# A change to a kernel

A Trainium2 kernel in Tile for eight cores. Each change is traced through the code before it is run; then its result is given, and at the end why.

## The inputs

From the reference program:

~~~python
D_MODEL = 1024
BATCH = 1
SEQ = 512
DEPTH = 2
N_MEM = 256
RMS_EPS = 1e-6
N_SUBNORMS = 6
ML_HEADS = 4
ML_QK_DIM = D_MODEL // 2 // ML_HEADS
ML_V_DIM = D_MODEL // ML_HEADS
ML_CHUNK = 64
ML_GATE_CAP = 15.0
ML_IN_WIDTH = 2 * ML_HEADS * ML_QK_DIM + 2 * D_MODEL + 2 * ML_HEADS
SB_HEADS = 16
SB_HEAD_DIM = D_MODEL // SB_HEADS
SB_BLOCK = 128
XA_HEADS = 4
XA_HEAD_DIM = D_MODEL // XA_HEADS
D_FF = -(-8 * D_MODEL // (3 * 256)) * 256
N_ML_LAYERS = (DEPTH + 1) // 2
N_SB_LAYERS = DEPTH // 2
kernel_name = "hybrid_mlstm_stickbreak_memxattn_trunk"
_drawn_inputs = setup_float32
def setup_float32(seed: int = 0) -> dict:
    key = jax.random.key(0)
    ks = jax.random.split(key, 16)
    def w(k, shape, fan_in):
        return jax.random.normal(k, shape, jnp.float32) * (fan_in ** -0.5)
    x = jax.random.normal(ks[0], (BATCH, SEQ, D_MODEL), jnp.float32)
    mem = jax.random.normal(ks[1], (BATCH, N_MEM, D_MODEL), jnp.float32)
    mem_norm_gain = 1.0 + 0.02 * jax.random.normal(ks[2], (D_MODEL,), jnp.float32)
    norm_gains = 1.0 + 0.02 * jax.random.normal(ks[3], (DEPTH, N_SUBNORMS, D_MODEL), jnp.float32)
    ml_w_in = w(ks[4], (N_ML_LAYERS, D_MODEL, ML_IN_WIDTH), D_MODEL)
    kb1, kb2 = jax.random.split(ks[5])
    b_in = 0.01 * jax.random.normal(kb1, (N_ML_LAYERS, ML_HEADS), jnp.float32)
    b_f = jnp.linspace(3.0, 6.0, ML_HEADS)[None, :] + 0.01 * jax.random.normal(kb2, (N_ML_LAYERS, ML_HEADS), jnp.float32)
    ml_b_gate = jnp.concatenate([b_in, b_f], axis=-1)
    ml_head_gain = 1.0 + 0.02 * jax.random.normal(ks[6], (N_ML_LAYERS, D_MODEL), jnp.float32)
    ml_w_out = w(ks[7], (N_ML_LAYERS, D_MODEL, D_MODEL), D_MODEL)
    sb_w_qkv = w(ks[8], (N_SB_LAYERS, D_MODEL, 3 * D_MODEL), D_MODEL)
    sb_w_out = w(ks[9], (N_SB_LAYERS, D_MODEL, D_MODEL), D_MODEL)
    xa_w_q = w(ks[10], (DEPTH, D_MODEL, D_MODEL), D_MODEL)
    xa_w_kv = w(ks[11], (DEPTH, D_MODEL, 2 * D_MODEL), D_MODEL)
    xa_w_o = w(ks[12], (DEPTH, D_MODEL, D_MODEL), D_MODEL)
    ffn_w_gate_up = w(ks[13], (DEPTH, D_MODEL, 2 * D_FF), D_MODEL)
    ffn_w_down = w(ks[14], (DEPTH, D_FF, D_MODEL), D_FF)
    return {"x": x, "mem": mem, "mem_norm_gain": mem_norm_gain, "norm_gains": norm_gains,
            "ml_w_in": ml_w_in, "ml_b_gate": ml_b_gate, "ml_head_gain": ml_head_gain, "ml_w_out": ml_w_out,
            "sb_w_qkv": sb_w_qkv, "sb_w_out": sb_w_out,
            "xa_w_q": xa_w_q, "xa_w_kv": xa_w_kv, "xa_w_o": xa_w_o,
            "ffn_w_gate_up": ffn_w_gate_up, "ffn_w_down": ffn_w_down}
def setup_float32(seed=0):
    import zlib
    import numpy as np
    out = dict(_drawn_inputs(seed))
    spreads = {}
    factors = {}
    for name, (base, spread) in spreads.items():
        noise = np.random.default_rng([zlib.crc32(name.encode()), seed]).standard_normal(out[name].shape)
        drawn = base * np.exp(spread * noise) if base else spread * noise
        out[name] = __import__('jax').numpy.asarray(drawn.astype(out[name].dtype))
    for name, factor in factors.items():
        out[name] = (out[name] * factor).astype(out[name].dtype)
    return out
def setup_inputs():
    return {k: jnp.asarray(v).astype(jnp.bfloat16) for k, v in setup_float32(0).items()}
~~~

## The kernel

This version passes the check below. Parts that the changes do not touch are left out, as marked.

~~~python
from concourse import mybir
import concourse.bass as bass
BF = mybir.dt.bfloat16
F32 = mybir.dt.float32
AF = mybir.ActivationFunctionType
ALU = mybir.AluOpType
AX = mybir.AxisListType
G8 = [list(range(8))]
EPS = 1e-6
NEG = -1.0e30
CAP = 5.0e14
LNEXP = "natural_log_exp_and_others"
EXPTANH = "exp_and_others"
H4 = ("core_a", "core_b")
ALL = ("core_a", "core_b", "hbm")
def input_shard_spec():
    return {
        "mem": (None, "hbm", None),
        "xa_w_q": (None, None, H4),
        "xa_w_o": (None, H4, None),
        "ffn_w_down": (None, ALL, None),
        "ml_head_gain": (None, ALL),
    }
def kernel(tc, ins, outs):
    nc = tc.nc
    with (
        tc.sbuf_pool(name="const", bufs=1) as cp,
        tc.sbuf_pool(name="wt", bufs=1) as wp,
        tc.sbuf_pool(name="act", bufs=1) as ap,
        tc.psum_pool(name="ps", bufs=8) as pp,
    ):
        with tc.manual_schedule():
            body(tc, nc, ins, outs, cp, wp, ap, pp)
def body(tc, nc, ins, outs, cp, wp, ap, pp):
    uid = [0]
    gate = [None]
    def load(out, in_):
        d = nc.sync.dma_start(out=out, in_=in_)
        if gate[0] is not None:
            tc.add_manual_dep(
                d.ins,
                gate[0].ins.name,
                mybir.DependencyInfo(mybir.DependencyClass.Sync, mybir.DependencyReason.DATA),
                reason="load after",
            )
            gate[0] = None
        return d
    def ps(shape, dt=F32):
        uid[0] += 1
        return pp.tile(shape, dt, name=f"ps{uid[0]}", tag="ps")
    def sb(shape, dt=BF, name="t", tag=None, bufs=None, pool=None):
        uid[0] += 1
        kw = {}
        if tag is not None:
            kw["tag"] = tag
        if bufs is not None:
            kw["bufs"] = bufs
        return (pool or ap).tile(shape, dt, name=f"{name}{uid[0]}", **kw)
    V, S, T, G = nc.vector, nc.scalar, nc.tensor, nc.gpsimd
# ... lines 60 to 68 left out
    vh = vpid // 2
    def run(*gens):
        for g in gens:
            for _ in g:
                pass
    def kview(a):
        return a.rearrange("(k p) n -> p k n", p=128)
# ... lines 76 to 91 left out
    def load_xa(l):
        w = sb([128, 8, 768], BF, "wxa", pool=wp, tag="A", bufs=1)
        load(out=w[:, :, 0:256], in_=kview(ins["xa_w_kv"][l][:, bass.ds(hid * 256, 256)]))
        load(out=w[:, :, 256:512], in_=kview(ins["xa_w_q"][l]))
        load(out=w[:, :, 512:768], in_=kview(ins["xa_w_kv"][l][:, bass.ds(hid * 256 + 1024, 256)]))
        wo = sb([128, 2, 1024], BF, "wxo", pool=wp, tag="wxo", bufs=2)
        load(out=wo[:], in_=ins["xa_w_o"][l].rearrange("(d p) n -> p d n", p=128))
        wxa.append((w, wo))
    def load_out(name):
        w = sb([128, 8, 1024], BF, "wout", pool=wp, tag="wout", bufs=1)
        yield w
        for q in range(4):
            load(out=w[:, 2 * q : 2 * q + 2, :], in_=kview(ins[name][0])[:, 2 * q : 2 * q + 2, :])
            yield
    ffw = []
    def load_gu(l):
        wgu = sb([128, 8, 704], BF, "wgu", pool=wp, tag="wgu", bufs=1)
        g = ins["ffn_w_gate_up"][l]
        ffw.append([wgu, None])
        for kk in range(2):
            for c in range(2):
                load(
                    out=wgu[:, 4 * kk : 4 * kk + 4, 352 * c : 352 * c + 352],
                    in_=kview(g[512 * kk : 512 * kk + 512, bass.ds(pid * 352 + 2816 * c, 352)]),
                )
                yield
    def load_dn(l):
        wdn = sb([128, 3, 1024], BF, "wdn", pool=wp, tag="wdn", bufs=1)
        d = ins["ffn_w_down"][l]
        load(out=wdn[:, 0:2, :], in_=kview(d[0:256, :]))
        load(out=wdn[0:96, 2, :], in_=d[256:352, :])
        ffw[l][1] = wdn
# ... lines 124 to 129 left out
    gu0 = load_gu(0)
    next(gu0)
    next(gu0)
    def load_sb():
        wsb = sb([128, 8, 384], BF, "wsb", pool=wp, tag="win")
        for j in range(3):
            load(out=wsb[:, :, 128 * j : 128 * j + 128], in_=kview(ins["sb_w_qkv"][0][:, bass.ds(pid * 128 + 1024 * j, 128)]))
        return wsb
    def tri(dt, cmp, base, pat, cm, fill, init, name):
        t = sb([128, 128], dt, name, pool=cp)
        G.memset(t[:], init)
        G.affine_select(out=t[:], in_=t[:], compare_op=cmp, fill=fill, base=base, pattern=[[pat, 128]], channel_multiplier=cm)
        return t
    def const(shape, dt, v, name):
        t = sb(shape, dt, name, pool=cp)
        V.memset(t[:], v)
        return t
# ... lines 147 to 170 left out
    o1024 = const([128, 128], BF, 1.0 / 1024, "o1024")
    ones = const([128, 128], BF, 1.0, "ones")
    o256 = const([128, 128], BF, 1.0 / 256, "o256")
    nones = const([128, 128], BF, -1.0, "nones")
    def act(out, in_, f, scale=1.0, bias=None, accum=None):
        kw = {}
        if accum is not None:
            kw["accum_out"] = accum
        return S.activation(out, in_, f, bias=(zc[: in_.shape[0], :] if bias is None else bias), scale=scale, **kw)
    def rstd_of(out, ss, scale):
        tmp = sb(list(out.shape), F32, "lnv", tag=f"lnv{'_'.join(map(str, out.shape))}", bufs=2)
        act(tmp[:], ss, AF.Ln, scale=scale, bias=epsc[: out.shape[0], :])
        act(out, tmp[:], AF.Exp, scale=-0.5)
    mm = T.matmul
    def warm(n):
        if n <= 0:
            return
        p = ps([128, 512])
        for _ in range(n):
            mm(p[:], lhsT=ident[:], rhs=ident[:].unsqueeze(1).broadcast_to([128, 4, 128]), start=True, stop=True)
    def s8(t):
        return t.rearrange("p (s f) -> p s f", s=8)
    def fl(t):
        return t.rearrange("p a b c -> p a (b c)")
    def coll(*dsts):
        return tc.collective(replica_groups=G8, shared_outs=list(dsts), sems=len(dsts))
    def a2a(cc, i, dst, src):
        inc = cc.remote_dma_broadcast_einops(dst, src, remote_sem=cc.sems[i], rearrange="R p S f -> S p R f")
        cc.wait_inc(cc.sems[i], inc, acquire=[dst])
    def ag(cc, i, dst, src):
        inc = cc.remote_dma_broadcast_einops(dst, src, remote_sem=cc.sems[i], repeat="R p f -> S p R f")
        cc.wait_inc(cc.sems[i], inc, acquire=[dst])
    warm(4)
    ssx = sb([128, 4], F32, "ssx")
# ... lines 205 to 209 left out
    GT = sb([128, 96], F32, "GT", pool=cp)
    V.tensor_copy(GT[:], gps[:])
    G2 = sb([128, 9], F32, "G2", pool=cp)
    def gain(l, i):
        return GT[:, (l * 6 + i) * 8 : (l * 6 + i) * 8 + 8]
    def gb(l, i, n, k0=0, nk=8):
        return gain(l, i)[:, k0 : k0 + nk].unsqueeze(2).broadcast_to([128, nk, n])
    for i in range(4):
# ... lines 218 to 235 left out
    for i in range(4):
# ... lines 237 to 240 left out
        V.scalar_tensor_tensor(gall[:, i, 0:1], vp[:, bass.ds(vh + 128, 1)], rs, bsel[:, 0:1], ALU.mult, ALU.add)
        V.scalar_tensor_tensor(gall[:, i, 1:2], vp[:, bass.ds(vh + 132, 1)], rs, bsel[:, 1:2], ALU.mult, ALU.add)
        S.mul(Vt[:, i, :], vp[:, 0:128], rs)
    qT = sb([128, 512], BF, "qT", tag="c512", bufs=4)
    kT = sb([128, 512], BF, "kT", tag="c512", bufs=4)
    og = sb([128, 512], BF, "og", tag="c512", bufs=4)
    def proj(c0):
        p = ps([128, 512])
        for k in range(8):
            mm(p[:], lhsT=wml[:, k, c0 : c0 + 128], rhs=hT[:, k, :], start=(k == 0), stop=(k == 7))
        return p
    memT = sb([128, 8, 128], BF, "memT", pool=cp)
    def mem_T(hf):
        tp = ps([128, 4, 128], BF)
        for k in range(4):
            T.transpose(tp[:, k, :], memn[:, 512 * hf + 128 * k : 512 * hf + 128 * k + 128], ident[:])
        V.tensor_tensor(
            memT[:, 4 * hf : 4 * hf + 4, :], tp[:], G2[:, 4 * hf : 4 * hf + 4].unsqueeze(2).broadcast_to([128, 4, 128]), ALU.mult
        )
    AB = {}
    def xa_kv(l, c0):
        w = wxa[l][0]
        t = sb([128, 2, 128], BF, "kvT", tag="kvT", bufs=2)
        p = ps([128, 2, 128])
        for d in range(2):
            for k in range(8):
                mm(p[:, d, :], lhsT=w[:, k, c0 + 128 * d : c0 + 128 * d + 128], rhs=memT[:, k, :], start=(k == 0), stop=(k == 7))
        return p, t
    def xa_A(l):
        w = wxa[l][0]
        kp, KT = xa_kv(l, 0)
        tps = []
        for d in range(2):
            tp = ps([128, 1024], BF)
            for k in range(8):
                T.transpose(tp[:, 128 * k : 128 * k + 128], w[:, k, 256 + 128 * d : 384 + 128 * d], ident[:])
            tps.append(tp)
        yield
        wqT = sb([128, 2, 1024], BF, "wqT", tag="wqT", bufs=1)
        V.tensor_scalar(KT[:], kp[:], 1.0 / 16, None, ALU.mult)
        for d in range(2):
            V.tensor_copy(wqT[:, d, 0:512], tps[d][:, 0:512])
            S.copy(wqT[:, d, 512:1024], tps[d][:, 512:1024])
        yield
        Aloc = sb([128, 8, 128], BF, "Aloc", tag="Aloc", bufs=1)
        AB["A", l] = Aloc
        pa = []
        for hf in range(2):
            p = ps([128, 4, 128])
            for k in range(4):
                for d in range(2):
                    mm(p[:, k, :], lhsT=wqT[:, d, 512 * hf + 128 * k : 512 * hf + 128 * k + 128], rhs=KT[:, d, :], start=(d == 0), stop=(d == 1))
            pa.append(p)
        yield
        for hf in range(2):
            if hf:
                yield
            V.tensor_tensor(
                Aloc[:, 4 * hf : 4 * hf + 4, :], pa[hf][:], gain(l, 2)[:, 4 * hf : 4 * hf + 4].unsqueeze(2).broadcast_to([128, 4, 128]), ALU.mult
            )
        yield
    def xa_B(l):
        wo = wxa[l][1]
        vp, VT = xa_kv(l, 512)
        yield
        V.tensor_copy(VT[:], vp[:])
        yield
        Bloc = sb([128, 1024], BF, "Bloc", tag="Bloc", bufs=1)
        AB["B", l] = Bloc
        pb = []
        for hf in range(2):
            p = ps([128, 512])
            for d in range(2):
                mm(p[:], lhsT=VT[:, d, :], rhs=wo[:, d, 512 * hf : 512 * hf + 512], start=(d == 0), stop=(d == 1))
            pb.append(p)
            yield
        V.tensor_copy(Bloc[:, 0:512], pb[0][:])
        yield
        AB["Bi", l] = S.copy(Bloc[:, 512:1024], pb[1][:])
        yield
    def xa_bufs(l):
        AB["AA", l] = sb([128, 8, 1024], BF, "Aall", pool=wp, tag="Aall", bufs=1)
        AB["BB", l] = sb([128, 8, 1024], BF, "Ball", pool=wp, tag="Ball", bufs=1)
    def send_B(cc, i, l, hf):
        ag(cc, i, AB["BB", l][:, :, 512 * hf : 512 * hf + 512], AB["B", l][:, 512 * hf : 512 * hf + 512])
    def send_A(cc, i, l, hf):
        ag(cc, i, AB["AA", l][:, :, 512 * hf : 512 * hf + 512], AB["A", l][:, 4 * hf : 4 * hf + 4, :].rearrange("p k m -> p (k m)"))
    GGs = {}
    def gg(l, i, l2, i2):
        if (l, i) not in GGs:
            t = sb([128, 8], F32, "gg", pool=cp)
            V.tensor_tensor(t[:], gain(l, i), gain(l2, i2), ALU.mult)
            GGs[l, i] = t
        return GGs[l, i]
    def bc8(t, f0, nf):
        return t[:, f0 : f0 + nf].unsqueeze(2).broadcast_to([128, nf, 64])
    PIECES = ((0, 4), (4, 2), (6, 2))
    class Post:
        def __init__(self, xT, l, i, nxt=None):
            self.xT, self.l, self.i, self.nxt = xT, l, i, nxt
            self.p = ps([128, 64])
            self.yg = sb([128, 8, 64], BF, "yg", tag="yg", bufs=1)
            self.g = gain(l, i)
            self.pend = []
            self.pi = []
            self.n = 0
            if nxt is not None:
                self.G = gg(l, i, *nxt)
                self.xg = sb([128, 8, 64], BF, "xg", tag="xg", bufs=1)
                V.tensor_tensor(self.xg[:], xT[:], gb(*nxt, 64), ALU.mult)
                self.ygg = sb([128, 8, 64], BF, "ygg", tag="ygg", bufs=1)
        def piece(self, y, f0, nf):
            sq = sb([128, nf, 64], BF, "sq", tag=f"sq{nf}", bufs=1 if nf == 4 else 2)
            self.pi.append(act(sq[:], y, AF.Square))
            c = slice(f0, f0 + nf)
            if self.nxt is not None:
                V.tensor_tensor(self.ygg[:, c, :], y, bc8(self.G, f0, nf), ALU.mult)
            V.tensor_tensor(self.yg[:, c, :], y, bc8(self.g, f0, nf), ALU.mult)
            self.pend.append((sq, nf))
        def stats(self):
            for sq, nf in self.pend:
                for k in range(nf):
                    mm(self.p[:], lhsT=o1024[:], rhs=sq[:, k, :], start=(self.n == 0), stop=(self.n == 7))
                    self.n += 1
            self.pend = []
        def end(self, wm=0, parts=((0, 4), (4, 4))):
            if self.nxt is not None:
                parts = HP
            self.stats()
            warm(wm)
            r = sb([128, 64], BF, "rr", tag="rr", bufs=2)
            rstd_of(r[:], self.p[:], 1.0)
            def rb(n):
                return r[:].unsqueeze(1).broadcast_to([128, n, 64])
            self.h = None
            if self.nxt is not None:
                self.h = sb([128, 8, 64], BF, "hl", tag="hl", bufs=1)
                t = sb([128, 8, 64], BF, "tt", tag="tt", bufs=2)
                def tt(f0, nf):
                    V.tensor_tensor(t[:, f0 : f0 + nf, :], self.ygg[:, f0 : f0 + nf, :], rb(nf), ALU.mult)
                tt(*parts[0])
                tt(*parts[1])
                for n, (f0, nf) in enumerate(parts):
                    if n == 2:
                        tt(f0, nf)
                    self.hi = V.tensor_tensor(self.h[:, f0 : f0 + nf, :], self.xg[:, f0 : f0 + nf, :], t[:, f0 : f0 + nf, :], ALU.add)
                parts = ((0, 8),)
            xn = sb([128, 8, 64], BF, "xT", tag="xT", bufs=2)
            t = sb([128, 8, 64], BF, "tt", tag="tt", bufs=2)
            for f0, nf in parts:
                V.tensor_tensor(t[:, f0 : f0 + nf, :], self.yg[:, f0 : f0 + nf, :], rb(nf), ALU.mult)
            for f0, nf in parts:
                V.tensor_tensor(xn[:, f0 : f0 + nf, :], self.xT[:, f0 : f0 + nf, :], t[:, f0 : f0 + nf, :], ALU.add)
            self.x = xn
            return xn
    def gemm64(w, rhs, po):
        for n, (f0, nf) in enumerate(PIECES):
            y = ps([128, nf, 64])
            for f in range(nf):
                F = f0 + f
                for m, r in enumerate((0, 1, 4, 5, 2, 3, 6, 7)):
                    mm(y[:, f, :], lhsT=w[:, r, 128 * F : 128 * F + 128], rhs=rhs(r), start=(m == 0), stop=(m == 7))
            if n:
                po.stats()
            po.piece(y[:], f0, nf)
    HP = ((0, 2), (2, 2), (4, 4))
    def gather(po, l, i, fill=None):
        xT = po.x
        h01 = sb([128, 2, 8, 2, 64], BF, "hg", tag="hg", bufs=2)
        h2 = sb([128, 8, 4, 64], BF, "hg", tag="hg", bufs=2)
        hg = [h01[:, 0], h01[:, 1], h2[:]]
        rg = sb([128, 8, 64], BF, "rg", tag="rg", bufs=1)
        with coll(*[fl(t) for t in hg], rg[:]) as cc:
            for q, (k0, nk) in enumerate(HP):
                ag(cc, q, fl(hg[q]), po.h[:, k0 : k0 + nk, :].rearrange("p k t -> p (k t)"))
            sq = sb([128, 8, 64], BF, "sqx", tag="sqx", bufs=1)
            V.tensor_tensor(sq[:], xT[:], xT[:], ALU.mult)
            p = ps([128, 64])
            for k in range(8):
                mm(p[:], lhsT=o1024[:], rhs=sq[:, k, :], start=(k == 0), stop=(k == 7))
            r = sb([128, 64], BF, "rr", tag="rr", bufs=2)
            rstd_of(r[:], p[:], 1.0)
            ag(cc, 3, rg[:], r[:])
            if fill is not None:
                fill()
        def hk(k):
            q = 0 if k < 2 else 1 if k < 4 else 2
            return hg[q][:, :, k - HP[q][0], :]
        return hk, rg
    def xattn(xT, l):
        A, B = AB["AA", l], AB["BB", l]
        sq = sb([128, 8, 64], BF, "sqx", tag="sqx", bufs=1)
        V.tensor_tensor(sq[:], xT[:], xT[:], ALU.mult)
        sps = []
        for h in range(2):
            sp = ps([128, 256])
            for k in range(8):
                for hf in range(2):
                    mm(
                        sp[64 * hf : 64 * hf + 64, :],
                        lhsT=xT[:, k, :],
                        rhs=A[:, 4 * hf + 2 * h : 4 * hf + 2 * h + 2, 128 * k : 128 * k + 128],
                        start=(k == 0),
                        stop=(k == 7),
                        tile_position=(0, 64 * hf),
                    )
            sps.append(sp)
            if h == 0:
                st = ps([128, 2])
                for hf in range(2):
                    for k in range(8):
                        mm(st[64 * hf : 64 * hf + 64, 0:1], lhsT=sq[:, k, :], rhs=o1024[:, 0:1], start=(k == 0), stop=(k == 7), tile_position=(0, 64 * hf))
                r = sb([128, 1], F32, "xr", tag="xr", bufs=2)
                rstd_of(r[:], st[:, 0:1], 1.0)
        PT = sb([128, 4, 128], BF, "PT", tag="PT", bufs=1)
        Ps, dgs = [], []
        for h in range(2):
            sp = sps[h]
            mx = sb([128, 1], F32, "mx", tag="mx", bufs=2)
            V.tensor_reduce(mx[:], sp[:], AX.X, ALU.max, negate=True)
            V.tensor_scalar(mx[:], mx[:], r[:], None, ALU.mult)
            P = sb([128, 256], BF, "P", tag="P", bufs=2)
            sm = sb([128, 1], F32, "sm", tag="sm", bufs=2)
            act(P[:], sp[:], AF.Exp, scale=r[:], bias=mx[:], accum=sm[:])
            Ps.append((P, sm))
        for h in range(2):
            P, sm = Ps[h]
            rc = sb([128, 1], F32, "rc", tag="rc", bufs=2)
            dg = sb([128, 128], BF, "dg", tag="dg", bufs=2)
            V.reciprocal(rc[:], sm[:])
            V.tensor_scalar(dg[:], ident[:], rc[:], None, ALU.mult)
            dgs.append(dg)
        warm(4)
        tps = []
        for h in range(2):
            tp = ps([128, 2, 128])
            for c in range(2):
                mm(tp[:, c, :], lhsT=Ps[h][0][:, 128 * c : 128 * c + 128], rhs=dgs[h][:], start=True, stop=True)
            if h == 0:
                S.copy(PT[:, 0:2, :], tp[:])
            else:
                V.tensor_copy(PT[:, 2:4, :], tp[:])
        po = Post(xT, l, 3, (l, 4))
        gemm64(B, lambda R: PT[:, R % 4, 64 * (R // 4) : 64 * (R // 4) + 64], po)
        po.end(6)
        return po
    def ffn(po0, l, tail=None, loads=None, nxt=None):
        hk, rg = gather(po0, l, 4)
        po = Post(po0.x, l, 5, nxt)
        S.preload_act_table_set(EXPTANH)
        wgu, wdn = ffw[l]
        aT = sb([128, 3, 512], BF, "aT", tag="aT", bufs=1)
        rgf = rg[:].rearrange("p s t -> p (s t)")
        GU = []
        def gu(i, p, c0, k0, nk=4):
            n = 128 if i < 2 else 96
            for k in range(k0, k0 + nk):
                mm(p[0:n, :], lhsT=wgu[:, k, c0 + 128 * i : c0 + 128 * i + n], rhs=hk(k), start=(k == 0), stop=(k == 7))
        for i in range(3):
            n = 128 if i < 2 else 96
            gp, up = ps([128, 512]), ps([128, 512])
            if i == 0:
                for k0, nk in HP:
                    gu(i, gp, 0, k0, nk)
                    gu(i, up, 352, k0, nk)
            else:
                gu(i, gp, 0, 0)
                gu(i, gp, 0, 4)
                gu(i, up, 352, 0)
                gu(i, up, 352, 4)
            gs = sb([128, 512], BF, "gs", tag="gs", bufs=2)
            gsi = V.tensor_tensor(gs[0:n, :], gp[0:n, :], rgf[0:n, :], ALU.mult)
            if i == 0 and loads is not None:
                loads(gsi)
            th = sb([128, 512], BF, "th", tag="thb", bufs=2)
            act(th[0:n, :], gs[0:n, :], AF.Tanh, scale=0.5)
            g1 = sb([128, 512], BF, "g1", tag="g1", bufs=2)
            V.tensor_tensor(g1[0:n, :], gs[0:n, :], rgf[0:n, :], ALU.mult)
            g2 = sb([128, 512], BF, "g2", tag="g2", bufs=2)
            V.scalar_tensor_tensor(g2[0:n, :], th[0:n, :], 1.0, g1[0:n, :], ALU.add, ALU.mult)
            V.scalar_tensor_tensor(aT[0:n, i, :], up[0:n, :], 0.5, g2[0:n, :], ALU.mult, ALU.mult)
        S.preload_act_table_set(LNEXP)
        PF = ((0, 2), (2, 2), (4, 2), (6, 1), (7, 1))
        rcvs = [sb([128, 8, nf, 64], BF, "frcv", tag=f"frcv{nf}", bufs=nf + 1) for _, nf in PF]
        pd = [ps([128, 512]) for _ in range(3)]
        for F in range(3):
            for i in range(2):
                mm(pd[F][:], lhsT=wdn[:, i, 128 * F : 128 * F + 128], rhs=aT[:, i, :], start=(i == 0), stop=False)
        with coll(*[fl(t[:]) for t in rcvs]) as cc:
            for q, (f0, nf) in enumerate(PF):
                snd = sb([128, 8, nf, 64], BF, "fsnd", tag="fsnd" if q == 2 else f"fsnd{nf}", bufs=1 if q == 2 else 2)
                for f in range(nf):
                    F = f0 + f
                    if F < 3:
                        p = pd[F]
                    else:
                        p = ps([128, 512])
                        for i in range(2):
                            mm(p[:], lhsT=wdn[:, i, 128 * F : 128 * F + 128], rhs=aT[:, i, :], start=(i == 0), stop=False)
                    mm(p[:], lhsT=wdn[0:96, 2, 128 * F : 128 * F + 128], rhs=aT[0:96, 2, :], start=False, stop=True)
                    V.tensor_copy(snd[:, 0:4, f, :], s8(p[:])[:, 0:4, :])
                    S.copy(snd[:, 4:8, f, :], s8(p[:])[:, 4:8, :])
                a2a(cc, q, fl(rcvs[q][:]), fl(snd[:]))
        for q, (f0, nf) in enumerate(PF):
            y = ps([128, nf, 64])
            for R in range(8):
                mm(y[:], lhsT=ident[:], rhs=rcvs[q][:, R, :, :], start=(R == 0), stop=(R == 7))
            po.piece(y[:], f0, nf)
        po.stats()
        if tail is not None:
            tail(po)
        po.end(0, ((0, 2), (2, 2), (4, 2), (6, 2)))
        return po
    def finish(xT):
        fo = sb([64, 4, 8, 256], BF, "fo", pool=wp, tag="wout", bufs=1)
        dst = outs[0][0].rearrange("(r t) d -> t r d", t=64)
        with coll(*[fo[:, q, :, :] for q in range(4)]) as cc:
            for q in range(4):
                fp = ps([64, 256], BF)
                for k in range(2):
                    T.transpose(fp[:, 128 * k : 128 * k + 128], xT[:, 2 * q + k, :], ident[:])
                fin = sb([64, 256], BF, "fin", tag="fin", bufs=4)
                if q % 2 == 0:
                    V.tensor_copy(fin[:], fp[:])
                else:
                    S.copy(fin[:], fp[:])
                ag(cc, q, fo[:, q, :, :], fin[:])
        for q in range(4):
            (sync if q % 2 == 0 else nc.scalar).dma_start(out=dst[:, :, 256 * q : 256 * q + 256], in_=fo[:, q, :, :])
    V.tensor_scalar(gall[:], gall[:], 600.0, None, ALU.min)
    ge = sb([128, 4, 2], F32, "ge")
    act(ge[:], gall[:], AF.Exp, scale=2.0 / 15)
    V.tensor_scalar(ge[:], ge[:], 1.0, None, ALU.add)
    rc = sb([128, 4, 2], F32, "rcg")
    V.reciprocal(rc[:], ge[:])
    ef = sb([128, 4], F32, "ef")
    act(ef[:], rc[:, :, 1], AF.Exp, scale=30.0, bias=n15[:])
    ig = sb([128, 4], F32, "ig")
    V.tensor_scalar(ig[:], rc[:, :, 0], -30.0, 15.0, ALU.mult, ALU.add)
    lfn = sb([128, 4], F32, "lfn")
    act(lfn[:], ef[:], AF.Ln, bias=onec[:])
    rbp = ps([128, 512])
    for i in range(4):
        mm(rbp[:, 128 * i : 128 * i + 128], lhsT=rsb[:, i : i + 1].broadcast_to([128, 128]), rhs=ident[:], start=True, stop=True)
    rb = sb([128, 512], BF, "rb", tag="c512", bufs=4)
    S.copy(rb[:], rbp[:])
    memn = sb([128, 1024], BF, "memn", tag="Bloc", bufs=1)
    ssm = sb([128, 1], F32, "ssm")
    junk = sb([128, 1024], BF, "junk", tag="junk", bufs=1)
    act(junk[:], memt[:], AF.Square, accum=ssm[:])
    rsm = sb([128, 1], F32, "rsm")
    rstd_of(rsm[:], ssm[:], 1.0 / 1024)
    kp = proj(264)
    V.tensor_copy(kT[:], kp[:])
# ... lines 595 to 598 left out
    mm(cf[:, 3:4], lhsT=onesf[:], rhs=lfn[:, 0:1], start=False, stop=True)
    V.tensor_tensor(asw[:, :, 0], ig[:], cf[:], ALU.add)
    V.tensor_copy(asw[:, :, 32], cf[:])
    V.tensor_scalar(memn[:], memt[:], rsm[:], None, ALU.mult)
    qp = ps([128, 512])
    def qproj(a, b):
        for k in range(a, b):
            mm(qp[:], lhsT=wml[:, k, 136:264], rhs=hT[:, k, :], start=(k == 0), stop=(k == 7))
# ... lines 607 to 610 left out
    V.tensor_tensor_scan(Rw[0:1, :], arow[0:1, :], zc[0:1, :].broadcast_to([1, 512]), 0.0, ALU.max, ALU.max)
    S.copy(Rw[32:33, :], arow[32:33, :])
    asb = sb([128, 4], F32, "asb")
    V.scalar_tensor_tensor(asb[:], lnx[:], -0.5, asw[:, :, 0], ALU.mult, ALU.add)
    gps2 = ps([128, 9], BF)
    T.transpose(gps2[:], grow2[:], ident[0:9, 0:9])
# ... lines 617 to 624 left out
    s2 = ps([128, 512])
    for j, (t, o) in enumerate(((s0, 0), (s1, 0), (s2, 0), (s2, 256))):
        w = 512 - 128 * j
        mm(t[:, o : o + w], lhsT=kT[:, 128 * j : 128 * j + 128], rhs=qT[:, 128 * j : 512], start=True, stop=True, skip_group_check=True)
        sps.append(t[:, o : o + w])
    Ds = [sb([128, 512 - 128 * j], BF, "DT", tag=f"w{512 - 128 * j}", bufs=4) for j in range(4)]
    for j in range(3):
        act(Ds[j][:, 128:], Mb[:, 128 * j + 128 : 512], AF.Exp, bias=asb[:, j : j + 1])
    mem_T(0)
    mem_T(1)
# ... lines 635 to 643 left out
    for j in range(4):
        w = 512 - 128 * j
        act(Ds[j][:, 0:128], Mb[:, 128 * j : 128 * j + 128], AF.Exp, bias=asb[:, j : j + 1])
        PTm.append(sb([128, w], BF, "PTm", tag=f"w{w}", bufs=4))
    def ptm(j):
        V.tensor_tensor(PTm[j][:], sps[j], Ds[j][:], ALU.mult)
# ... lines 650 to 655 left out
    ptm(3)
    oe = sb([128, 512], F32, "oe", tag="th", bufs=2)
    act(oe[:], oc[:], AF.Exp, scale=-1.0)
    act(oe[:], oe[:], AF.Ln, bias=onec[:])
    act(og[:], oe[:], AF.Exp, scale=-1.0)
    emb = sb([128, 512], BF, "emb", tag="c512", bufs=4)
    act(emb[:], nmb[:], AF.Exp)
    den = ps([128, 512])
    num = ps([128, 512])
    for t, L in ((den, lambda j: ones[:]), (num, lambda j: Vt[:, j, :])):
        for j in range(4):
            mm(t[:, 128 * j : 512], lhsT=L(j), rhs=PTm[j][:], start=(j == 0), stop=(j == 3))
    dab = sb([128, 512], BF, "dab", tag="c512", bufs=4)
    act(dab[:], den[:], AF.Abs)
    snd = sb([128, 8, 3, 64], BF, "msnd", tag="fsnd", bufs=1)
    V.tensor_copy(snd[:, :, 1, :], s8(num[:]))
    V.scalar_tensor_tensor(snd[:, :, 0, :], s8(num[:]), G2[:, 8:9], s8(og[:]), ALU.mult, ALU.mult)
    snl = V.scalar_tensor_tensor(snd[:, :, 2, :], s8(emb[:]), CAP, s8(dab[:]), ALU.min, ALU.max)
    xa_bufs(0)
    fA, fB = xa_A(0), xa_B(0)
    rcv = sb([128, 8, 3, 64], BF, "mrcv", tag="aT", bufs=1)
    xT = sb([128, 8, 64], BF, "xT", tag="xT", bufs=2)
    with coll(fl(rcv[:]), AB["AA", 0][:, :, 0:512], AB["AA", 0][:, :, 512:1024], AB["BB", 0][:, :, 0:512], AB["BB", 0][:, :, 512:1024]) as cc:
        a2a(cc, 0, fl(rcv[:]), fl(snd[:]))
        next(fA)
        next(fA)
        gate[0] = snl
        next(gu0)
        next(fA)
        zsq = sb([128, 4, 64], BF, "zsq")
        act(zsq[:], rcv[:, 0:8:2, 2, :], AF.Square, scale=EPS ** 0.5)
        usq = sb([128, 8, 64], BF, "usq", tag="sqx", bufs=1)
        V.tensor_tensor(usq[:], rcv[:, :, 1, :], rcv[:, :, 1, :], ALU.mult)
        next(fA)
        send_A(cc, 1, 0, 0)
        hs = ps([128, 4, 64])
        mm(hs[:], lhsT=ident[:], rhs=zsq[:], start=True, stop=False)
        mm(hs[:], lhsT=o256[:], rhs=usq[:, 0:8:2, :], start=False, stop=False)
        mm(hs[:], lhsT=o256[:], rhs=usq[:, 1:8:2, :], start=False, stop=True)
        lnh = sb([128, 4, 64], F32, "lnh")
        act(lnh[:], hs[:], AF.Ln)
        rh = sb([128, 4, 64], BF, "rh")
        act(rh[:], lnh[:], AF.Exp, scale=-0.5)
        next(fA)
        send_A(cc, 2, 0, 1)
        xT0p = ps([128, 512], BF)
        for k in range(8):
            T.transpose(xT0p[:, 64 * k : 64 * k + 64], xo[:, 128 * k : 128 * k + 128], ident[0:64, 0:64])
        next(fB)
        S.copy(xT[:], s8(xT0p[:]))
        hN = sb([128, 8, 64], BF, "hN", tag="hN", bufs=1)
        for e in range(2):
            V.tensor_tensor(hN[:, e:8:2, :], rcv[:, e:8:2, 0, :], rh[:], ALU.mult)
        next(fB)
        po = Post(xT, 0, 1)
        gemm64(wout0, lambda r: hN[:, r, :], po)
        next(fB)
        po.stats()
        next(fB)
        next(fB)
        send_B(cc, 3, 0, 0)
        x = po.end()
        next(fB)
        send_B(cc, 4, 0, 1)
        gate[0] = AB["Bi", 0]
        run(gu0)
    po = xattn(x, 0)
    fA, fB = xa_A(1), xa_B(1)
    def loads0(first):
        gate[0] = first
        w = load_sb()
        load_xa(1)
        late.append(w)
    def loads1(po):
        gate[0] = po.pi[2]
        for _ in range(3):
            next(gu1)
    gu1 = load_gu(1)
    def fill1(po):
        loads1(po)
        next(fA)
    late = []
    wo1 = load_out("sb_w_out")
    wout1 = next(wo1)
    gate[0] = po.pi[0]
    load_dn(0)
    next(wo1)
    next(wo1)
    po = ffn(po, 0, fill1, loads0, (1, 0))
    wsb = late[0]
    hk, rg = gather(po, 1, 0, lambda: next(fA))
    po = Post(po.x, 1, 1)
    xa_bufs(1)
    S.preload_act_table(AF.Softplus)
    rgf = rg[:].rearrange("p s t -> p (s t)")
    qs = sb([128, 512], BF, "qs", tag="c512", bufs=4)
    ks = sb([128, 512], BF, "ks", tag="c512", bufs=4)
    vs = sb([128, 4, 128], BF, "vs")
    qk = [ps([128, 512]), ps([128, 512])]
    for k0, nk in HP:
        for c in range(2):
            for k in range(k0, k0 + nk):
                qk1 = mm(qk[c][:], lhsT=wsb[:, k, 128 * c : 128 * c + 128], rhs=hk(k), start=(k == 0), stop=(k == 7))
        if k0 == 0:
            gate[0] = qk1
            run(wo1)
            run(gu1)
            load_dn(1)
    rcol = ps([128, 4])
    for i in range(4):
        mm(rcol[:, i : i + 1], lhsT=rgf[0:1, 128 * i : 128 * i + 128], rhs=prowb[:, 0:1], start=True, stop=True)
    V.scalar_tensor_tensor(qs[:], qk[0][:], 0.125, rgf, ALU.mult, ALU.mult)
    for e in (256, 0):
        V.tensor_tensor(ks[:, e : e + 256], qk[1][:, e : e + 256], rgf[:, e : e + 256], ALU.mult)
    rcs = sb([128, 4], F32, "rcs")
    V.tensor_copy(rcs[:], rcol[:])
    def vproj(i):
        p = ps([128, 128])
        for k in range(8):
            for e in range(2):
                mm(p[64 * e : 64 * e + 64, :], lhsT=hk(k)[:, 2 * i + e, :], rhs=wsb[:, k, 256:384], start=(k == 0), stop=(k == 7), tile_position=(0, 64 * e))
        V.tensor_scalar(vs[:, i, :], p[:], rcs[:, i : i + 1], None, ALU.mult)
    Zb = {}
# ... lines 779 to 785 left out
    W = (512, 384, 384)
    SP, AT = {}, {}
    def zj(t, j):
        return t[:, 256:384] if j == 3 else t[:, 0 : 512 - 128 * j]
    for h in range(2):
        e = 64 * h
        for b in (2, 1, 0):
            for j in ((0,), (1,), (2, 3))[b]:
                mm(zj(Zb[h, b], j), lhsT=ks[e : e + 64, 128 * j : 128 * j + 128], rhs=qs[e : e + 64, 128 * j : 512], start=False, stop=True, skip_group_check=True)
            s = sb([128, W[b]], BF, "SP", tag=("w512", "w384", "w384b")[b], bufs=4)
            act(s[:], Zb[h, b][:, 0 : W[b]], AF.Softplus)
            SP[h, b] = s
    S.preload_act_table_set(LNEXP)
    def spj(h, j):
        return zj(SP[h, min(j, 2)], j)
    def accum(h):
        for b in (2, 1, 0):
            for j in ((0,), (1,), (3, 2))[b]:
                zz = zj(Zb[h, b], j)
                for i in range(3, j, -1):
                    mm(zz[:, 128 * (i - j) :], lhsT=nones[:], rhs=spj(h, i), start=False, stop=False, skip_group_check=True)
                mm(zz, lhsT=ntri[:], rhs=spj(h, j), start=False, stop=True, skip_group_check=True)
            a = sb([128, W[b]], BF, "AT", tag=("w512", "w384", "w384b")[b], bufs=4)
            act(a[:], Zb[h, b][:, 0 : W[b]], AF.Exp)
            AT[h, b] = a
    next(fA)
    next(fA)
    next(fA)
    vproj(1)
    vproj(2)
    vproj(3)
    accum(0)
    next(fB)
    next(fB)
    accum(1)
    on = ps([128, 512])
# ... lines 822 to 824 left out
    osn = sb([128, 8, 64], BF, "osn")
    osi = V.tensor_copy(osn[:], s8(on[:]))
    orc = sb([128, 8, 64], BF, "orc", tag="hN", bufs=1)
    with coll(AB["AA", 1][:, :, 0:512], AB["AA", 1][:, :, 512:1024], orc[:], AB["BB", 1][:, :, 0:512], AB["BB", 1][:, :, 512:1024]) as cc:
        send_A(cc, 0, 1, 0)
        send_A(cc, 1, 1, 1)
        a2a(cc, 2, orc[:], osn[:])
        next(fB)
        next(fB)
        next(fB)
        send_B(cc, 3, 1, 0)
        next(fB)
        send_B(cc, 4, 1, 1)
    gemm64(wout1, lambda r: orc[:, r, :], po)
    po = xattn(po.end(), 1)
    po = ffn(po, 1)
    xT = po.x
    finish(xT)
~~~

## The check

Each version is built for the chip and then run in the instruction-level simulator with its race detector on. The run must end, and the outputs must be finite and agree with the reference within bounds. A version can fail by a data race, a semaphore race, a deadlock, NaN or inf, wrong values, a read of memory that it has not written, or a refusal by the build. The simulator fills memory that was never written with NaN and refuses most reads of bytes that still belong to an earlier tile. Tile gives a tile its slot at its first write; tiles of one tag take their slots in the order in which the code first writes them, while other ready work may be reordered; a deadlock over slots is found when the kernel is built. The race detector takes semaphore waits and drains, with what follows from them, as order. Queue order serves between TensorE's matmuls and transposes, except in the row-tile case below; on another engine it does not order a compute instruction's write after an earlier compute instruction's read, whatever the distance. It also counts as data races, when nothing orders them, two engines on one PSUM bank and 32-partition quadrant, reads included; two matmuls from different row tiles of one tiling mode into one bank and quadrant; and two Pool instructions in which different Q7 cores both read or both write the same 16 partitions, the cores being counted from each operand's start partition. A wait on an engine's compute instruction covers its earlier compute instructions. Most reads of SBUF or PSUM bytes last written under another tensor's name are refused, padding included.

## Change 1, to the kernel above

~~~diff
--- before.py
+++ after.py
@@ -336,7 +336,8 @@
         return t[:, f0 : f0 + nf].unsqueeze(2).broadcast_to([128, nf, 64])
     PIECES = ((0, 4), (4, 2), (6, 2))
     class Post:
-        def __init__(self, xT, l, i, nxt=None):
+        def __init__(self, xT, l, i, nxt=None, sg=None):
+            self.sg = sg
             self.xT, self.l, self.i, self.nxt = xT, l, i, nxt
             self.p = ps([128, 64])
             self.yg = sb([128, 8, 64], BF, "yg", tag="yg", bufs=1)
@@ -347,7 +348,10 @@
             if nxt is not None:
                 self.G = gg(l, i, *nxt)
                 self.xg = sb([128, 8, 64], BF, "xg", tag="xg", bufs=1)
-                V.tensor_tensor(self.xg[:], xT[:], gb(*nxt, 64), ALU.mult)
+                for k0 in (0, 4):
+                    V.tensor_tensor(self.xg[:, k0 : k0 + 4, :], xT[:, k0 : k0 + 4, :], gb(*nxt, 64, k0, 4), ALU.mult)
+                    if sg is not None and k0 == 0:
+                        ag(sg.cc, 0, fl(sg.xg), flk(self.xg[:, 0:4, :]))
                 self.ygg = sb([128, 8, 64], BF, "ygg", tag="ygg", bufs=1)
         def piece(self, y, f0, nf):
             sq = sb([128, nf, 64], BF, "sq", tag=f"sq{nf}", bufs=1 if nf == 4 else 2)
@@ -355,6 +359,8 @@
             c = slice(f0, f0 + nf)
             if self.nxt is not None:
                 V.tensor_tensor(self.ygg[:, c, :], y, bc8(self.G, f0, nf), ALU.mult)
+                if self.sg is not None and f0 == 0:
+                    ag(self.sg.cc, 1, fl(self.sg.yg), flk(self.ygg[:, 0:4, :]))
             V.tensor_tensor(self.yg[:, c, :], y, bc8(self.g, f0, nf), ALU.mult)
             self.pend.append((sq, nf))
         def stats(self):
@@ -365,11 +371,12 @@
             self.pend = []
         def end(self, wm=0, parts=((0, 4), (4, 4))):
             if self.nxt is not None:
-                parts = HP
+                parts = HP if self.sg is None else HS
             self.stats()
             warm(wm)
             r = sb([128, 64], BF, "rr", tag="rr", bufs=2)
             rstd_of(r[:], self.p[:], 1.0)
+            self.r = r
             def rb(n):
                 return r[:].unsqueeze(1).broadcast_to([128, n, 64])
             self.h = None
@@ -403,12 +410,42 @@
             if n:
                 po.stats()
             po.piece(y[:], f0, nf)
-    HP = ((0, 2), (2, 2), (4, 4))
+    HP = ((0, 1), (1, 1), (2, 2), (4, 4))
+    HS = ((4, 2), (6, 2), (0, 4))
+    def flk(t):
+        return t.rearrange("p k t -> p (k t)")
+    def gview(t, o, nk):
+        return t[:, 512 * o : 512 * (o + nk)].rearrange("p (r k t) -> p r k t", r=8, k=nk)
+    class Split:
+        def __init__(self):
+            a = sb([128, 4096], BF, "hg", tag="hg", bufs=2)
+            b = sb([128, 4096], BF, "hg", tag="hg", bufs=2)
+            self.xg, self.yg = gview(a, 0, 4), gview(a, 4, 4)
+            self.h = [gview(b, 0, 2), gview(b, 2, 2), gview(b, 4, 4)]
+            self.rg = sb([128, 8, 2, 64], BF, "rg", tag="rg", bufs=1)
+            self.cm = coll(fl(self.xg), fl(self.yg), *[fl(t) for t in self.h], fl(self.rg[:]))
+            self.cc = self.cm.__enter__()
+        def hk(self, k):
+            q = 2 if k < 4 else k // 2 - 2
+            return self.h[q][:, :, k - HS[q][0], :]
+        def finish(self, po):
+            for q, (k0, nk) in enumerate(HS):
+                ag(self.cc, 2 + q, fl(self.h[q]), flk(po.h[:, k0 : k0 + nk, :]))
+            sq = sb([128, 8, 64], BF, "sqx", tag="sqx", bufs=1)
+            V.tensor_tensor(sq[:], po.x[:], po.x[:], ALU.mult)
+            p = ps([128, 64])
+            for k in range(8):
+                mm(p[:], lhsT=o1024[:], rhs=sq[:, k, :], start=(k == 0), stop=(k == 7))
+            r = sb([128, 2, 64], BF, "rl", tag="rl", bufs=1)
+            rstd_of(r[:, 0, :], p[:], 1.0)
+            i = V.tensor_tensor(r[:, 1, :], r[:, 0, :], po.r[:], ALU.mult)
+            ag(self.cc, 5, fl(self.rg[:]), flk(r[:]))
+            self.cm.__exit__(None, None, None)
+            return i
     def gather(po, l, i, fill=None):
         xT = po.x
-        h01 = sb([128, 2, 8, 2, 64], BF, "hg", tag="hg", bufs=2)
-        h2 = sb([128, 8, 4, 64], BF, "hg", tag="hg", bufs=2)
-        hg = [h01[:, 0], h01[:, 1], h2[:]]
+        hb = sb([128, 4096], BF, "hg", tag="hg", bufs=2)
+        hg = [gview(hb, k0, nk) for k0, nk in HP]
         rg = sb([128, 8, 64], BF, "rg", tag="rg", bufs=1)
         with coll(*[fl(t) for t in hg], rg[:]) as cc:
             for q, (k0, nk) in enumerate(HP):
@@ -420,17 +457,18 @@
                 mm(p[:], lhsT=o1024[:], rhs=sq[:, k, :], start=(k == 0), stop=(k == 7))
             r = sb([128, 64], BF, "rr", tag="rr", bufs=2)
             rstd_of(r[:], p[:], 1.0)
-            ag(cc, 3, rg[:], r[:])
+            ag(cc, len(HP), rg[:], r[:])
             if fill is not None:
                 fill()
         def hk(k):
-            q = 0 if k < 2 else 1 if k < 4 else 2
+            q = (0, 1, 2, 2, 3, 3, 3, 3)[k]
             return hg[q][:, :, k - HP[q][0], :]
         return hk, rg
     def xattn(xT, l):
         A, B = AB["AA", l], AB["BB", l]
         sq = sb([128, 8, 64], BF, "sqx", tag="sqx", bufs=1)
         V.tensor_tensor(sq[:], xT[:], xT[:], ALU.mult)
+        po = Post(xT, l, 3, (l, 4), Split())
         sps = []
         for h in range(2):
             sp = ps([128, 256])
@@ -480,43 +518,70 @@
                 S.copy(PT[:, 0:2, :], tp[:])
             else:
                 V.tensor_copy(PT[:, 2:4, :], tp[:])
-        po = Post(xT, l, 3, (l, 4))
         gemm64(B, lambda R: PT[:, R % 4, 64 * (R // 4) : 64 * (R // 4) + 64], po)
-        po.end(6)
         return po
     def ffn(po0, l, tail=None, loads=None, nxt=None):
-        hk, rg = gather(po0, l, 4)
+        sg = po0.sg
+        hk = sg.hk
+        wgu = ffw[l][0]
+        X, Y = [ps([128, 512]), ps([128, 512])], [ps([128, 512]), ps([128, 512])]
+        def g0(P, c, rhs, ks, start, stop):
+            for k in ks:
+                mm(P[c][:], lhsT=wgu[:, k, 352 * c : 352 * c + 128], rhs=rhs(k), start=(k == start), stop=(k == stop))
+        g0(X, 0, lambda k: sg.xg[:, :, k, :], (0, 1), 0, 7)
+        po0.stats()
+        g0(X, 0, lambda k: sg.xg[:, :, k, :], (2, 3), 0, 7)
+        g0(X, 1, lambda k: sg.xg[:, :, k, :], range(4), 0, 7)
+        g0(Y, 0, lambda k: sg.yg[:, :, k, :], range(4), 0, 3)
+        g0(Y, 1, lambda k: sg.yg[:, :, k, :], range(4), 0, 3)
+        po0.end()
+        last = sg.finish(po0)
+        if loads is not None:
+            loads(last)
         po = Post(po0.x, l, 5, nxt)
         S.preload_act_table_set(EXPTANH)
-        wgu, wdn = ffw[l]
+        wdn = ffw[l][1]
         aT = sb([128, 3, 512], BF, "aT", tag="aT", bufs=1)
-        rgf = rg[:].rearrange("p s t -> p (s t)")
-        GU = []
-        def gu(i, p, c0, k0, nk=4):
+        rg = sg.rg
+        def v8(t, n):
+            return t[0:n, :].rearrange("p (s t) -> p s t", s=8)
+        def gu(i, p, c0):
             n = 128 if i < 2 else 96
-            for k in range(k0, k0 + nk):
-                mm(p[0:n, :], lhsT=wgu[:, k, c0 + 128 * i : c0 + 128 * i + n], rhs=hk(k), start=(k == 0), stop=(k == 7))
+            for k in (4, 5, 6, 7, 0, 1, 2, 3):
+                mm(p[0:n, :], lhsT=wgu[:, k, c0 + 128 * i : c0 + 128 * i + n], rhs=hk(k), start=(k == 4), stop=(k == 3))
         for i in range(3):
             n = 128 if i < 2 else 96
-            gp, up = ps([128, 512]), ps([128, 512])
+            rx, rr = rg[0:n, :, 0, :], rg[0:n, :, 1, :]
+            def t512(name, tag=None):
+                return sb([128, 512], BF, name, tag=tag or name, bufs=2)
             if i == 0:
-                for k0, nk in HP:
-                    gu(i, gp, 0, k0, nk)
-                    gu(i, up, 352, k0, nk)
+                for q in range(2):
+                    for c in range(2):
+                        g0(X, c, hk, (4 + 2 * q, 5 + 2 * q), 0, 7)
+                fs = []
+                for c in range(2):
+                    b = t512("g2")
+                    V.tensor_tensor(v8(b, n), v8(Y[c], n), rr, ALU.mult)
+                    a = t512("g1")
+                    V.tensor_tensor(v8(a, n), v8(X[c], n), rx, ALU.mult)
+                    f = t512("gs")
+                    V.tensor_tensor(f[:], a[:], b[:], ALU.add)
+                    fs.append(f)
+                    if c == 0:
+                        th = t512("thb")
+                        act(th[:], f[:], AF.Tanh, scale=0.5)
+                g1, up = fs
             else:
-                gu(i, gp, 0, 0)
-                gu(i, gp, 0, 4)
-                gu(i, up, 352, 0)
-                gu(i, up, 352, 4)
-            gs = sb([128, 512], BF, "gs", tag="gs", bufs=2)
-            gsi = V.tensor_tensor(gs[0:n, :], gp[0:n, :], rgf[0:n, :], ALU.mult)
-            if i == 0 and loads is not None:
-                loads(gsi)
-            th = sb([128, 512], BF, "th", tag="thb", bufs=2)
-            act(th[0:n, :], gs[0:n, :], AF.Tanh, scale=0.5)
-            g1 = sb([128, 512], BF, "g1", tag="g1", bufs=2)
-            V.tensor_tensor(g1[0:n, :], gs[0:n, :], rgf[0:n, :], ALU.mult)
-            g2 = sb([128, 512], BF, "g2", tag="g2", bufs=2)
+                gp, up = ps([128, 512]), ps([128, 512])
+                gu(i, gp, 0)
+                gu(i, up, 352)
+                gs = t512("gs")
+                V.tensor_tensor(v8(gs, n), v8(gp, n), rx, ALU.mult)
+                th = t512("thb")
+                act(th[0:n, :], gs[0:n, :], AF.Tanh, scale=0.5)
+                g1 = t512("g1")
+                V.tensor_tensor(v8(g1, n), v8(gs, n), rx, ALU.mult)
+            g2 = t512("g2")
             V.scalar_tensor_tensor(g2[0:n, :], th[0:n, :], 1.0, g1[0:n, :], ALU.add, ALU.mult)
             V.scalar_tensor_tensor(aT[0:n, i, :], up[0:n, :], 0.5, g2[0:n, :], ALU.mult, ALU.mult)
         S.preload_act_table_set(LNEXP)
@@ -539,7 +604,7 @@
                             mm(p[:], lhsT=wdn[:, i, 128 * F : 128 * F + 128], rhs=aT[:, i, :], start=(i == 0), stop=False)
                     mm(p[:], lhsT=wdn[0:96, 2, 128 * F : 128 * F + 128], rhs=aT[0:96, 2, :], start=False, stop=True)
                     V.tensor_copy(snd[:, 0:4, f, :], s8(p[:])[:, 0:4, :])
-                    S.copy(snd[:, 4:8, f, :], s8(p[:])[:, 4:8, :])
+                    lev = S.copy(snd[:, 4:8, f, :], s8(p[:])[:, 4:8, :])
                 a2a(cc, q, fl(rcvs[q][:]), fl(snd[:]))
         for q, (f0, nf) in enumerate(PF):
             y = ps([128, nf, 64])
@@ -548,7 +613,7 @@
             po.piece(y[:], f0, nf)
         po.stats()
         if tail is not None:
-            tail(po)
+            tail(lev)
         po.end(0, ((0, 2), (2, 2), (4, 2), (6, 2)))
         return po
     def finish(xT):
@@ -680,7 +745,7 @@
         next(fA)
         next(fA)
         gate[0] = snl
-        next(gu0)
+        run(gu0)
         next(fA)
         zsq = sb([128, 4, 64], BF, "zsq")
         act(zsq[:], rcv[:, 0:8:2, 2, :], AF.Square, scale=EPS ** 0.5)
@@ -717,30 +782,25 @@
         x = po.end()
         next(fB)
         send_B(cc, 4, 0, 1)
-        gate[0] = AB["Bi", 0]
-        run(gu0)
     po = xattn(x, 0)
     fA, fB = xa_A(1), xa_B(1)
+    wo1 = load_out("sb_w_out")
+    wout1 = next(wo1)
+    gu1 = load_gu(1)
     def loads0(first):
         gate[0] = first
+        load_dn(0)
         w = load_sb()
         load_xa(1)
         late.append(w)
-    def loads1(po):
-        gate[0] = po.pi[2]
-        for _ in range(3):
-            next(gu1)
-    gu1 = load_gu(1)
-    def fill1(po):
-        loads1(po)
+        next(wo1)
+        next(wo1)
+    def fill1(last):
+        gate[0] = last
+        next(gu1)
+        next(gu1)
         next(fA)
     late = []
-    wo1 = load_out("sb_w_out")
-    wout1 = next(wo1)
-    gate[0] = po.pi[0]
-    load_dn(0)
-    next(wo1)
-    next(wo1)
     po = ffn(po, 0, fill1, loads0, (1, 0))
     wsb = late[0]
     hk, rg = gather(po, 1, 0, lambda: next(fA))
~~~

### Trace

1. The diff, hunk by hunk.
 - `Post.__init__`: takes `sg`; `xg` is written in halves (0,4) and (4,4), and half 0 is sent with `ag(sg.cc, 0, ...)`.
 - `piece`: when `f0 == 0` it sends `ygg[:, 0:4, :]` on index 1.
 - `end`: `parts = HP if self.sg is None else HS`; `self.r` is kept.
 - `HP` grows from three pieces to four, (0,1),(1,1),(2,2),(4,4); `HS`, `flk`, `gview` and `Split` are new. Tag "hg" now holds 4096 bf16 per tile, "rg" up to 1024, and "rl" is new.
 - `gather`: one "hg" tile, four views, index `len(HP)` for `rg`, new `hk` table.
 - `xattn`: `Split()` and `Post` move ahead of the scores; `po.end(6)` is removed.
 - `ffn`: banks X0, X1, Y0, Y1, factored first block, `loads(last)` earlier, `tail(lev)`.
 - Trunk: `run(gu0)` earlier, `load_dn(0)` and two `wo1` steps inside `loads0`, and `fill1` takes two `gu1` steps.

2. The `xg` halves: `gb(*nxt, 64, k0, 4)` gives `gain[:, k0:k0+4]` broadcast to [128,4,64], which matches `xT[:, k0:k0+4, :]`. k0=0 and k0=4 cover all eight columns. `flk` is defined below the class but is first called when a `Post` is built with `sg`, by which time `body` has bound it.

3. Views. `gview(a, 0, 4)` spans elements 0 to 2047 and `gview(a, 4, 4)` spans 2048 to 4095. In `b`, (0,2) is 0 to 1023, (2,2) is 1024 to 2047, (4,4) is 2048 to 4095. No overlap. A send of [128,256] meets `fl` of [128,8,256], and `flk(r[:])` of [128,128] meets `fl(rg)` of [128,8,128]. There are six destinations and indices 0, 1, 2 to 4 and 5. In `gather` there are four views plus `rg`, and index 4 for `rg`, so five of each.

4. `hk` in `Split`: k=4,5 give q=0 and local 0,1; k=6,7 give q=1 and local 0,1; k=0..3 give q=2 and local 0..3. In `gather` the table (0,1,2,2,3,3,3,3) with starts 0,1,2,4 gives locals 0,0,0,1,0..3. Both index correctly.

5. Slots of "hg", two buffers: layer 0 `Split` takes both with `a` and `b`. `hb` of layer 1 needs `a`, whose last readers are the Y matmuls, all issued before. Layer 1's `Split` then needs `b` (last read by `gu` at i=2) and `hb` (last read by `vproj`). Every reader precedes the claim in code, so there is no slot cycle.

6. PSUM slots, eight banks of one tag, given at first write. Around `ffn` the live ones are the last `y`, `po0.p`, X0, X1, Y0, Y1 and the statistics `p` of `Split.finish`: seven. `self.p` created early in `xattn` is first written in `stats()`, so it holds nothing during the scores. The later `gp, up` pairs reuse released banks.

7. Does the interleaving of `po0.stats()` break X0's group? X0 starts at k=0 and continues with k=1, then the `stats` matmuls go to the `po0.p` bank, then k=2,3. The Trainium skill's PSUM page says `first_mm` clears bits only in its own bank's zero region, so a group in another bank is unharmed. The final X matmuls take k=4,5 then 6,7 with start 0 never met and stop at 7.

8. The arithmetic of the first block: for k below 4, h = xg + ygg·r, so gate = (W·xg + W·h[4..7])·rx + (W·ygg)·rx·r. `rg[:, :, 0]` holds rx and `rg[:, :, 1]` holds rx·r, as `finish` writes them. `g1, up = fs` are both already scaled, while blocks 1 and 2 use `gs*rx` against raw `up`; the product is equal. Tag "g2" sees b, b, g2 with two buffers, and the first `b` is read by its `f` before the third is written. Each `V.tensor_tensor` there has one PSUM input.

9. Loads. `wdn = ffw[l][1]` follows `loads(last)`, and `loads0` runs `load_dn(0)` first. For layer 1 `load_dn(1)` runs in the `qk` loop, after `run(gu1)`, whose first step in `fill1` appended `ffw[1]`. The waits of the `gate` instructions name earlier work, so no cycle is seen.

10. Who uses `HP`, now of four pieces? `gather`, the `qk` loop, and `Post.end`. In `end` the lines outside the hunks are unchanged: `tt(*parts[0])`, `tt(*parts[1])`, then `for n, (f0, nf) in enumerate(parts):` with `if n == 2: tt(f0, nf)`. Is every piece of `t` written before the add?

11. With `HS` (three pieces): tt(4,2), tt(6,2), and at n=2 tt(0,4). All eight columns are written. The `xattn` posts are complete.

12. With `HP`: the post made in `ffn` by `Post(po0.x, l, 5, nxt)` for layer 0 has `nxt = (1, 0)` and `sg` None. `end` replaces the passed parts by `HP`. tt(0,1) and tt(1,1) are written; n=0 and n=1 add columns 0 and 1; n=2 runs tt(2,2) and adds columns 2,3; n=3 has (4,4), `if n == 2` is false, so no `tt` runs. The add still reads `t[:, 4:8, :]`.

13. Does another line write those bytes? `t` is a fresh `sb([128, 8, 64], BF, "tt", tag="tt", bufs=2)` with its own name. Its only writer is `tt`. The next `t`, for `xn`, is a different tile made later. Columns 4 to 7, 512 bytes per partition, are unwritten under this name. The slot was used by earlier "tt" tiles, such as those of `po0.end()`, so the bytes stand under another tensor's name and the read is refused. The old `HP` had n=2 as its last piece, (4,4), which is why one test sufficed.

14. Is that path always reached? `po = ffn(po, 0, fill1, loads0, (1, 0))` is unconditional, and `po.end(0, ...)` ends it. `gather(po, 1, 0, ...)` would then send this `h`.

15. Space: "rg" grows by 1024 bytes and "rl" adds 256, 1280 bytes per partition; the "hg" slots already held tiles of 8192 bytes. Some allocations are in lines left out, so the total cannot be formed.

16. Weighing: the traced slots, banks, sends and algebra close. The unwritten half of `t` in the layer 0 `ffn` post is certain on every schedule. A build refusal over space is only possible and has no printed support. Forecast: the simulator stops on the add reading `t[:, 4:8, :]`, bytes never written under that tile's name.

Verdict before the run: it reads memory that it has not written, or goes out of bounds (chance of passing: 3 in 100).

### Result

The version read memory that it had not written, or went out of bounds.

~~~text
concourse.bass_interp.WorkerFailure: Worker process crashed during simulation: 1 (exit code 1), 2 (exit code 1), 3 (exit code 1), 4 (exit code 1), 5 (exit code 1), 6 (exit code 1), 7 (exit code 1), 8 (exit code 1)
Worker 1 raised RuntimeError: Attempt to read data for sbuf tensor tt257_1271 (id: 181) accessed memory that's potentially conflicting with
- tt184_944 (line 58, id: 130)
(The other workers' errors are in this exception's `raised`, and on stderr.)
~~~

## Trying a fix

Steps 12 and 13 already found this: the refused `tt257_1271` is likely the `t` whose columns 4 to 7 the fourth `HP` piece adds unwritten, while `tt184_944` is an earlier tile of tag "tt". Every piece from `n` = 2 onward needs its own `tt` before the add.

~~~diff
--- before.py
+++ after.py
@@ -389,5 +389,5 @@
                 tt(*parts[1])
                 for n, (f0, nf) in enumerate(parts):
-                    if n == 2:
+                    if n >= 2:
                         tt(f0, nf)
                     self.hi = V.tensor_tensor(self.h[:, f0 : f0 + nf, :], self.xg[:, f0 : f0 + nf, :], t[:, f0 : f0 + nf, :], ALU.add)
~~~

With `HP`, n = 2 now writes columns 2 and 3 and n = 3 writes 4 to 7, so `t` is whole before each add; `HS` keeps its three products. No tile, bank or send is added. The build already accepted the space. What the stop hid is unproven: the five-way `gather`, the `qk` loop and layer 1's `Split`, where a race or a wrong value could show. Their indices and slots close when traced, so passing is likely. Chance of passing: 82 in 100.

The patched version passed the check.

The run confirms the cause: with `tt` run for every piece from n = 2 on, the read is no longer refused and the whole check passes, which the forecast had left open for `gather`, the `qk` loop and layer 1's `Split`. The patch cures the fault, for it computes the missing product; its one line adds nothing else and gives up no part of the change. The try's "whole before each add" claims too much: with `HP`, at the adds of n = 0 to 2 columns 4 to 7 are still unwritten, but the columns that each add reads have been written. The patched version was not run on a chip.

## Why change 1 failed

The deciding rule, from the check, is that most reads of SBUF or PSUM bytes last written under another tensor's name are refused. In the kernel before, `HP` had three pieces, so n == 2 was the last one and a single test served.

By the code, a chip would add an older post's product into columns 4 to 7 of `h`, giving wrong values (not run).

The trace in hindsight. Step 12 decided it, and step 13 foresaw the refusal under another tensor's name.

A statement in it is false. Step 8: "Each `V.tensor_tensor` there has one PSUM input". The add into `f` takes `a` and `b`, both in SBUF, so it has none; the legality it argued for still holds.

Recounted, step 15 is 1024 + 256 = 1280 bytes. That step left its total open because lines are left out. The failing version had already been built, and the patched version keeps these sizes and the slots, sends and loads of steps 3 to 9, so those doubts close for the simulator.

To carry over. When a change adds pieces to a shared tuple of ranges, walk every loop over it that selects a piece by a literal index, and check that each piece is still written before it is read.
